# A change to a kernel

A Trainium2 kernel in Tile. Each change is traced through the code before it is run; then its result is given, and at the end why.

## The reference

~~~python
import jax, jax.numpy as jnp
from jax import lax
import numpy as np
D_MODEL = 2048
BATCH = 1
SEQ = 256
DEPTH = 2
CHUNK = 64
N_MIXERS = 2
N_HEADS = 16
HEAD_DIM = D_MODEL // N_HEADS
Q_BLOCK = 128
SGU_CHUNK = 128
SGU_WIDTH = D_MODEL
SGU_GROUPS = 16
SGU_GROUP_DIM = SGU_WIDTH // SGU_GROUPS
D_FF = 4 * D_MODEL
N_FOX = (DEPTH + 1) // 2
N_SGU = DEPTH // 2
EPS = 1e-6
NEG_INF = -1e30
kernel_name = "fox_gmlp_interleaved_hybrid"
def rmsnorm(x, g):
    xf = x.astype(jnp.float32)
    y = xf * lax.rsqrt(jnp.mean(xf * xf, axis=-1, keepdims=True) + EPS)
    return (y * g.astype(jnp.float32)).astype(x.dtype)
def forgetting_attention(h, w_in, b_f, g_q, g_k, w_out):
    B, S, _ = h.shape
    proj = h @ w_in
    q, k, v, f_logit = jnp.split(proj, [D_MODEL, 2 * D_MODEL, 3 * D_MODEL], axis=-1)
    q = q.reshape(B, S, N_HEADS, HEAD_DIM)
    k = k.reshape(B, S, N_HEADS, HEAD_DIM)
    v = v.reshape(B, S, N_HEADS, HEAD_DIM)
    q = rmsnorm(q, g_q).astype(jnp.float32) * (HEAD_DIM ** -0.5)
    k = rmsnorm(k, g_k).astype(jnp.float32)
    log_f = jax.nn.log_sigmoid((f_logit + b_f).astype(jnp.float32))
    c = jnp.cumsum(log_f, axis=1).transpose(0, 2, 1)
    outs = []
    for i in range(S // Q_BLOCK):
        q0 = i * Q_BLOCK
        kend = q0 + Q_BLOCK
        qb = q[:, q0:kend]
        kb = k[:, :kend]
        vb = v[:, :kend]
        s = jnp.einsum('bqhd,bkhd->bhqk', qb, kb)
        s = s + (c[:, :, q0:kend, None] - c[:, :, None, :kend])
        q_pos = q0 + jnp.arange(Q_BLOCK)
        k_pos = jnp.arange(kend)
        mask = k_pos[None, :] <= q_pos[:, None]
        s = jnp.where(mask[None, None], s, NEG_INF)
        p = jax.nn.softmax(s, axis=-1)
        outs.append(jnp.einsum('bhqk,bkhd->bqhd', p.astype(vb.dtype), vb))
    o = jnp.concatenate(outs, axis=1).reshape(B, S, D_MODEL)
    return o @ w_out
def spatial_gating(h, w_in, b_in, g_v, w_s, b_s, w_out):
    B, S, _ = h.shape
    uv = jax.nn.gelu(h @ w_in + b_in)
    u, v = jnp.split(uv, 2, axis=-1)
    n_chunks = S // SGU_CHUNK
    v = v.reshape(B, n_chunks, SGU_CHUNK, SGU_GROUPS, SGU_GROUP_DIM)
    v = rmsnorm(v, g_v)
    tril = jnp.tril(jnp.ones((SGU_CHUNK, SGU_CHUNK), dtype=bool))
    w_causal = jnp.where(tril[None], w_s, jnp.zeros_like(w_s))
    mixed = jnp.einsum('gts,bnsgd->bntgd', w_causal, v)
    mixed = mixed + b_s.T[None, None, :, :, None]
    gated = u * mixed.reshape(B, S, SGU_WIDTH)
    return gated @ w_out
def squared_relu_mlp(h, w1, w2):
    a = jax.nn.relu(h @ w1)
    return (a * a) @ w2
def setup_inputs(seed: int = 0) -> dict:
    key = jax.random.key(seed)
    ks = jax.random.split(key, 20)
    f32 = jnp.float32
    d_in = D_MODEL ** -0.5
    x = jax.random.normal(ks[0], (BATCH, SEQ, D_MODEL), f32)
    g_mix = 1.0 + 0.05 * jax.random.normal(ks[1], (DEPTH, D_MODEL), f32)
    g_mlp = 1.0 + 0.05 * jax.random.normal(ks[2], (DEPTH, D_MODEL), f32)
    fox_w_in = d_in * jax.random.normal(ks[3], (N_FOX, D_MODEL, 3 * D_MODEL + N_HEADS), f32)
    fox_b_f = jnp.linspace(2.0, 6.0, N_HEADS, dtype=f32)[None, :] + 0.1 * jax.random.normal(ks[4], (N_FOX, N_HEADS), f32)
    fox_g_q = 1.0 + 0.05 * jax.random.normal(ks[5], (N_FOX, HEAD_DIM), f32)
    fox_g_k = 1.0 + 0.05 * jax.random.normal(ks[6], (N_FOX, HEAD_DIM), f32)
    fox_w_out = d_in * jax.random.normal(ks[7], (N_FOX, D_MODEL, D_MODEL), f32)
    sgu_w_in = d_in * jax.random.normal(ks[8], (N_SGU, D_MODEL, 2 * SGU_WIDTH), f32)
    sgu_b_in = 0.02 * jax.random.normal(ks[9], (N_SGU, 2 * SGU_WIDTH), f32)
    sgu_g_v = 1.0 + 0.05 * jax.random.normal(ks[10], (N_SGU, SGU_GROUPS, SGU_GROUP_DIM), f32)
    sgu_w_s = 0.5 * SGU_CHUNK ** -0.5 * jax.random.normal(ks[11], (N_SGU, SGU_GROUPS, SGU_CHUNK, SGU_CHUNK), f32)
    sgu_b_s = 1.0 + 0.1 * jax.random.normal(ks[12], (N_SGU, SGU_GROUPS, SGU_CHUNK), f32)
    sgu_w_out = SGU_WIDTH ** -0.5 * jax.random.normal(ks[13], (N_SGU, SGU_WIDTH, D_MODEL), f32)
    mlp_w1 = d_in * jax.random.normal(ks[14], (DEPTH, D_MODEL, D_FF), f32)
    mlp_w2 = 0.5 * D_FF ** -0.5 * jax.random.normal(ks[15], (DEPTH, D_FF, D_MODEL), f32)
    return {"x": x, "g_mix": g_mix, "g_mlp": g_mlp,
            "fox_w_in": fox_w_in, "fox_b_f": fox_b_f, "fox_g_q": fox_g_q, "fox_g_k": fox_g_k, "fox_w_out": fox_w_out,
            "sgu_w_in": sgu_w_in, "sgu_b_in": sgu_b_in, "sgu_g_v": sgu_g_v, "sgu_w_s": sgu_w_s, "sgu_b_s": sgu_b_s, "sgu_w_out": sgu_w_out,
            "mlp_w1": mlp_w1, "mlp_w2": mlp_w2}
def reference(x, g_mix, g_mlp, fox_w_in, fox_b_f, fox_g_q, fox_g_k, fox_w_out,
              sgu_w_in, sgu_b_in, sgu_g_v, sgu_w_s, sgu_b_s, sgu_w_out, mlp_w1, mlp_w2):
    for i in range(DEPTH):
        h = rmsnorm(x, g_mix[i])
        j = i // N_MIXERS
        if i % N_MIXERS == 0:
            x = x + forgetting_attention(h, fox_w_in[j], fox_b_f[j], fox_g_q[j], fox_g_k[j], fox_w_out[j])
        else:
            x = x + spatial_gating(h, sgu_w_in[j], sgu_b_in[j], sgu_g_v[j], sgu_w_s[j], sgu_b_s[j], sgu_w_out[j])
        h = rmsnorm(x, g_mlp[i])
        x = x + squared_relu_mlp(h, mlp_w1[i], mlp_w2[i])
    return x
_drawn_inputs = setup_inputs
def setup_inputs(seed=0):
    import zlib
    import numpy as np
    out = dict(_drawn_inputs(seed))
    spreads = {}
    factors = {'fox_g_q': 3.941, 'fox_g_k': 4.481, 'sgu_b_in': 5.017, 'sgu_g_v': 6.966}
    for name, (base, spread) in spreads.items():
        noise = np.random.default_rng([zlib.crc32(name.encode()), seed]).standard_normal(out[name].shape)
        drawn = base * np.exp(spread * noise) if base else spread * noise
        out[name] = __import__('jax').numpy.asarray(drawn.astype(out[name].dtype))
    for name, factor in factors.items():
        out[name] = (out[name] * factor).astype(out[name].dtype)
    return out
~~~

## The kernel

This version passes the check below. Parts that the changes do not touch are left out, as marked.

~~~python
from contextlib import ExitStack
import concourse.bass as bass
import concourse.tile as tile
from concourse import mybir
from concourse.masks import make_identity
F32 = mybir.dt.float32
F32R = mybir.dt.float32r
AF = mybir.ActivationFunctionType
ALU = mybir.AluOpType
AX = mybir.AxisListType
P = 128
D = 2048
S = 256
NT = S // P
KB = D // P
HEADS = 16
HD = D // HEADS
DFF = 4 * D
NSL = 512
GH = 4
EPS = 1e-6
NEG_INF = -1e30
C_GMIX0, C_GMLP0, C_GMIX1, C_GMLP1 = 0, 16, 32, 48
# ... lines 24 to 52 stand in the diff
            self.nc.scalar.copy(out=hi[:, sl], in_=self.staged[i][:, sl])
    def split_lo(self, i):
        if i >= len(self.halves):
            return
        st, hi = self.staged[i], self.split[i][0]
        lo = self.split[i][1] = self.p_split.tile([P, HALF], F32R, name="w_lo")
        for sl in self.pieces(i):
            self.nc.vector.tensor_tensor(out=lo[:, sl], in0=st[:, sl], in1=hi[:, sl].bitcast(F32), op=ALU.subtract)
    def pieces(self, i):
        n = 2 if i < 2 else 1
        w = HALF // n
        return [slice(j * w, (j + 1) * w) for j in range(n)]
    def at(self, step, fn):
        self.tasks.setdefault(step, []).append(fn)
    def unit_x(self, chunks, opnd, done, by_token=False):
        nc = self.nc
        acc = []
        for c, src in enumerate(chunks):
            for h in range(2):
                i = len(self.halves)
                self.halves.append(src[:, h * HALF:(h + 1) * HALF])
                def work(i=i, k0=c * 4 + h * 2):
                    if not acc:
                        acc.extend(self.acc() for _ in range(NT))
                    hi, lo = self.split[i]
                    o = getattr(self, opnd)
                    order = [(k, t) for k in range(2) for t in range(NT)]
                    if by_token and k0 == KB - 2:
                        order.sort(key=lambda kt: kt[1])
                    for k, t in order:
                        kb = k0 + k
                        ws = slice(k * NSL, (k + 1) * NSL)
                        xh = o[:, kb, 0, t * P:(t + 1) * P]
                        xl = o[:, kb, 1, t * P:(t + 1) * P]
                        nc.tensor.matmul(out=acc[t], lhsT=xh, rhs=hi[:, ws], start=(kb == 0), stop=False)
                        nc.tensor.matmul(out=acc[t], lhsT=xh, rhs=lo[:, ws], start=False, stop=False)
                        nc.tensor.matmul(out=acc[t], lhsT=xl, rhs=hi[:, ws], start=False, stop=(kb == KB - 1))
                self.steps.append(work)
        last = len(self.steps) - 1
        self.at(last, lambda: done(acc, last))
        return last
    def mm_w(self, i, acc, kb, opnd):
        nc = self.nc
        hi, lo = self.split[i]
        o = getattr(self, opnd)
        ws = slice((kb % 8) * P, (kb % 8 + 1) * P)
        nc.tensor.matmul(out=acc, lhsT=hi[:, ws], rhs=o[:, kb, :, :].rearrange("p a s -> p (a s)"),
                         start=(kb == 0), stop=False)
        nc.tensor.matmul(out=acc[:, 0:S], lhsT=lo[:, ws], rhs=o[:, kb, 0, :], start=False, stop=(kb == KB - 1))
    def chunk_w(self, src, opnd, done):
        i = len(self.halves)
        self.halves += [src[:, 0:HALF], src[:, HALF:]]
        acc = []
        for h in range(2):
            def work(h=h):
                if not acc:
                    acc.append(self.acc())
                for kb in range(8 * h, 8 * h + 8):
                    self.mm_w(i + h, acc[0], kb, opnd)
            self.steps.append(work)
# ... lines 113 to 138 stand in the diff
        return self.p_aux.tile([P, NSL], F32, name="aux")
    def rsqrt(self, ss, n, inv, name):
        nc = self.nc
        v = self.small.tile([P, n], F32, name=name + "_v")
        r = self.small.tile([P, n], F32, name=name)
        nc.vector.tensor_scalar(out=v, in0=ss, scalar1=inv, scalar2=EPS, op0=ALU.mult, op1=ALU.add)
# ... lines 145 to 151 stand in the diff
        tot = self.small.tile([P, NT], F32, name="tot_" + key)
        self.nc.vector.tensor_reduce(out=tot, in_=ss, axis=AX.X, op=ALU.add)
        self.r[key] = self.rsqrt(tot, NT, 1.0 / D, "r_" + key)
    def h_init(self, i):
        for k in (2 * i, 2 * i + 1):
            self.put_scaled(self.xT[:, k * S:(k + 1) * S], C_GMIX0, k)
    def put_scaled(self, src, gcol, kb):
        nc = self.nc
        g = self.par[:, gcol + kb:gcol + kb + 1]
        hi, lo = self.H[:, kb, 0, :], self.H[:, kb, 1, :]
        nc.scalar.activation(out=hi, in_=src, func=AF.Copy, scale=g)
        nc.vector.scalar_tensor_tensor(out=lo, in0=src, scalar=g, in1=hi.bitcast(F32), op0=ALU.mult, op1=ALU.subtract)
    def put_parts(self, src, hi, lo):
        nc = self.nc
        nc.scalar.copy(out=hi, in_=src)
        nc.vector.tensor_tensor(out=lo, in0=src, in1=hi.bitcast(F32), op=ALU.subtract)
    def residual(self, n, acc, scale, out=False):
        nc = self.nc
        for t in range(NT):
            w = NSL // 2 if out and n == 3 else NSL
            for a in range(0, NSL, w):
                c0 = n * NSL + a
                xs, part = self.x[:, t, c0:c0 + w], acc[t][:, a:a + w]
                if scale is None:
                    nc.vector.tensor_tensor(out=xs, in0=part, in1=xs, op=ALU.add)
                else:
                    nc.vector.scalar_tensor_tensor(out=xs, in0=part, scalar=scale[:, t:t + 1], in1=xs,
                                                   op0=ALU.mult, op1=ALU.add)
                if out:
                    nc.sync.dma_start(out=self.out[t * P:(t + 1) * P, c0:c0 + w], in_=xs)
    def next_norm(self, n, step, gcol, key):
        nc = self.nc
        if n == 0:
            self.ss[key] = self.small.tile([P, NT, 4], F32, name="ss_" + key)
        for t in range(NT):
            self.square_sum(self.ss[key], t, n)
        def transposes():
            for i in range(2):
                ps = self.aux()
                for j in range(2):
                    f0 = (4 * n + 2 * i + j) * P
                    for t in range(NT):
                        nc.tensor.transpose(out=ps[:, j * S + t * P:j * S + (t + 1) * P],
                                            in_=self.x[:, t, f0:f0 + P], identity=self.ident)
                for j in range(2):
                    self.put_scaled(ps[:, j * S:(j + 1) * S], gcol, 4 * n + 2 * i + j)
            if n == 3:
                self.total_rsqrt(self.ss[key], key)
        return transposes
    def fox(self):
        nc, ins = self.nc, self.ins
        last = {}
        for g in range(4):
            for w in range(3):
                u = g * 3 + w
                src = [ins["fox_in"][u * 4 + c] for c in range(4)]
                done = (lambda acc, step, g=g, w=w: self.fox_qk(g, w, acc, step)) if w < 2 else (
                    lambda acc, step, g=g: self.fox_v(g, acc, step))
# ... lines 210 to 228 left out
    def alloc_a(self):
        self.A = self.p_a.tile([P, KB, 2, S], F32R, name="A")
# ... lines 231 to 241 left out
    def fox_f(self):
# ... lines 243 to 249 left out
        def parts():
# ... lines 251 to 253 left out
        def products():
            ps = self.aux()
# ... lines 256 to 260 left out
        def by_token():
            ps = self.zf = self.aux()
# ... lines 263 to 289 left out
    def fox_c(self):
# ... lines 291 to 293 left out
        ps = self.aux()
# ... lines 295 to 316 left out
    def fox_qk(self, g, w, acc, step):
# ... lines 318 to 333 left out
        def transposes():
            for hp in range(2):
                ps = self.aux()
# ... lines 337 to 355 left out
    def fox_scores(self, g, hp):
# ... lines 357 to 359 left out
        p0, p1 = self.aux(), self.aux()
# ... lines 361 to 374 left out
    def fox_softmax(self, g):
        nc, s = self.nc, self.s
        parts = (slice(0, P), slice(P, P + S))
# ... lines 378 to 392 left out
    def fox_pT(self, g, hp):
# ... lines 394 to 396 left out
        for h in (2 * hp, 2 * hp + 1):
            ps = self.aux()
            for b in range(3):
                nc.tensor.transpose(out=ps[:, b * P:(b + 1) * P], in_=self.s[:, h, b * P:(b + 1) * P],
                                    identity=self.ident)
            nc.scalar.copy(out=self.pT[:, h, :], in_=ps[:, 0:S + P])
    def fox_av(self, g, hp):
        nc = self.nc
        ps = self.aux()
        for j in range(2):
            h = 2 * hp + j
            nc.tensor.matmul(out=ps[:, j * S:(j + 1) * S], lhsT=self.v[:, 0, h * HD:(h + 1) * HD],
                             rhs=self.pT[:, h, 0:S], start=True, stop=False)
            nc.tensor.matmul(out=ps[:, j * S + P:(j + 1) * S], lhsT=self.v[:, 1, h * HD:(h + 1) * HD],
                             rhs=self.pT[:, h, S:S + P], start=False, stop=True)
        kb = g * GH + 2 * hp
        src = ps.rearrange("p (h s) -> p h s", s=S)
        self.put_parts(src, self.A[:, kb:kb + 2, 0, :], self.A[:, kb:kb + 2, 1, :])
    def out_proj(self, name, gcol, key):
        for n in range(4):
            def done(acc, step, n=n):
                self.residual(n, acc, None)
# ... lines 419 to 466 stand in the diff
    def sgu_load(self):
        nc = self.nc
        self.end_mix()
        self.sg = self.mix()
        self.wsT = self.sg.tile([P, 16, P], F32, name="wsT")
        nc.sync.dma_start(out=self.wsT, in_=self.ins["sgu_ws"])
# ... lines 473 to 489 stand in the diff
        bv = self.sg.tile([P, NSL], F32, name="bv")
        bs = self.sg.tile([P, 4, P], F32, name="bs")
        nc.scalar.dma_start(out=bv, in_=self.ins["sgu_bv"][n])
        nc.scalar.dma_start(out=bs, in_=self.ins["sgu_bs"][n])
        v = self.sg.tile([P, NT, 4, HD], F32, name="v_sg")
        sq = self.sg.tile([P, NT, 4, HD], F32, name="v_sq")
        for t in range(NT):
            vt = v[:, t].rearrange("p g d -> p (g d)")
            nc.vector.scalar_tensor_tensor(out=vt, in0=acc[t], scalar=r[:, t:t + 1], in1=bv, op0=ALU.mult,
                                           op1=ALU.add)
            nc.scalar.activation(out=vt, in_=vt, func=AF.Gelu_apprx_tanh)
        ss = self.small.tile([P, NT * 4], F32, name="ss_v")
        v8, sq8 = v.rearrange("p t g d -> p (t g) d"), sq.rearrange("p t g d -> p (t g) d")
        def norm1():
            nc.vector.tensor_tensor(out=sq8, in0=v8, in1=v8, op=ALU.mult)
            nc.vector.tensor_reduce(out=ss, in_=sq8, axis=AX.X, op=ALU.add)
            self.rv = self.rsqrt(ss, NT * 4, 1.0 / HD, "r_v")
        def norm2():
            nc.vector.tensor_tensor(out=sq8, in0=v8, in1=self.rv.unsqueeze(2).broadcast_to([P, NT * 4, HD]),
                                    op=ALU.mult)
        def mix():
            for gp in range(2):
                ps = self.aux()
                for j in range(2):
                    g = 2 * gp + j
                    for t in range(NT):
                        nc.tensor.matmul(out=ps[:, j * S + t * P:j * S + (t + 1) * P], lhsT=sq[:, t, g, :],
                                         rhs=self.wsT[:, 4 * n + g, :], start=True, stop=True)
                for j in range(2):
                    g = 2 * gp + j
                    gv = self.par[:, C_GV + 4 * n + g:C_GV + 4 * n + g + 1]
                    nc.vector.scalar_tensor_tensor(
                        out=self.mixT[:, 4 * n + g, :].rearrange("p (t s) -> p t s", t=NT),
                        in0=ps[:, j * S:(j + 1) * S].rearrange("p (t s) -> p t s", t=NT), scalar=gv,
                        in1=bs[:, g, :].unsqueeze(1).broadcast_to([P, NT, P]), op0=ALU.mult, op1=ALU.add)
        self.at(step + 1, norm1)
        self.at(step + 3, norm2)
# ... lines 527 to 533 stand in the diff
        nc.vector.tensor_tensor(out=a, in0=a, in1=self.rb, op=ALU.mult)
        def gelu():
            nc.scalar.activation(out=a, in_=a, func=AF.Gelu_apprx_tanh, bias=self.par[:, C_BU + kb:C_BU + kb + 1])
        def gate():
            nc.vector.tensor_tensor(out=a, in0=a, in1=self.mixT[:, kb, :], op=ALU.mult)
        def parts():
            self.put_parts(a, self.A[:, kb, 0, :], self.A[:, kb, 1, :])
        self.at(step + 1, gelu)
        self.at(step + 2, gate)
        self.at(step + 3, parts)
    def run(self):
        tc, nc, ins = self.tc, self.nc, self.ins
        with ExitStack() as ctx:
            pool = lambda name, bufs, **kw: ctx.enter_context(tc.tile_pool(name=name, bufs=bufs, **kw))
            const = pool("const", 1)
            self.p_stage = pool("stage", STAGE_BUFS)
            self.p_split = pool("split", SPLIT_BUFS)
            self.small = pool("small", 1)
            self.tmp = pool("tmp", 2)
            dram = pool("dram", 1, space=bass.MemoryType.DRAM)
            self.p_acc = pool("acc", 4, space=bass.MemoryType.PSUM)
            self.p_aux = pool("aux", 4, space=bass.MemoryType.PSUM)
            self.p_a = pool("a", 1)
            mix = ctx.enter_context(ExitStack())
            self.mix = lambda: mix.enter_context(tc.tile_pool(name="mix", bufs=1))
            self.end_mix = mix.close
            self.att = self.mix()
            self.ss, self.r = {}, {}
            self.H = const.tile([P, KB, 2, S], F32R, name="H")
            self.x = const.tile([P, NT, D], F32, name="x_res")
            self.par = const.tile([P, N_PAR], F32, name="par")
            self.c_dram = dram.tile([HEADS, S], F32, name="c_dram")
            self.ident = const.tile([P, P], F32, name="ident")
            self.tri = const.tile([P, P], F32, name="tri")
# ... lines 568 to 573 stand in the diff
            self.sgu()
            self.mlp(1, "mlp1", None, None)
            with tc.manual_schedule():
                nc.gpsimd.dma_start(out=self.par, in_=ins["par"])
                xT = self.xT = self.p_a.tile([P, 2 * KB * S], F32, name="A")
# ... lines 579 to 585 stand in the diff
                warm = self.aux()
                for i in range(4):
                    nc.tensor.matmul(out=warm[:, 0:2 * P], lhsT=self.UO[:, 0:P], rhs=self.UO, start=True, stop=True)
                make_identity(nc, self.ident)
                nc.gpsimd.memset(self.tri, 0.0)
                nc.gpsimd.affine_select(out=self.tri, in_=self.tri, compare_op=ALU.is_ge, fill=NEG_INF, base=0,
# ... lines 592 to 598 stand in the diff
                    self.split_hi(i)
                    self.split_lo(i)
                nc.vector.tensor_scalar(out=self.gq, in0=self.par[:, C_GQ:C_GQ + 1], scalar1=float(HD) ** -0.5,
                                        scalar2=None, op0=ALU.mult)
                self.split_hi(SPLIT_AHEAD)
# ... lines 604 to 614 stand in the diff
                        fn()
                    i += 1
def _x_chunks(w):
    n = w.shape[1] // NSL
    v = w.reshape(4, 4, P, n, NSL).transpose(3, 0, 2, 1, 4)
    return v.reshape(n * 4, P, 4 * NSL)
# ... lines 621 to 626 stand in the diff
    wi = i["fox_w_in"][0]
    qkv = wi[:, :3 * D].reshape(D, 3, 4, NSL).transpose(0, 2, 1, 3).reshape(D, 3 * D)
    sw, sb = i["sgu_w_in"][0], i["sgu_b_in"][0]
    par = [cols(i["g_mix"][0]), cols(i["g_mlp"][0]), cols(i["g_mix"][1]), cols(i["g_mlp"][1]),
           cols(i["fox_g_q"][0]), cols(i["fox_g_k"][0]), cols(i["sgu_g_v"][0]), cols(sb[:D]),
           np.broadcast_to(i["fox_b_f"][0], (P, HEADS))]
    x = i["x"][0]
    a = {
        "x": x.reshape(NT, P, D).transpose(1, 0, 2).reshape(P, NT * D),
        "xT": x.T.reshape(KB, P, S).transpose(1, 0, 2).reshape(P, KB * S),
        "par": np.concatenate(par, axis=1),
        "fox_in": _x_chunks(qkv),
# ... lines 639 to 645 stand in the diff
        "sgu_ws": i["sgu_w_s"][0].transpose(2, 0, 1),
        "sgu_bv": np.broadcast_to(sb[D:].reshape(4, 1, NSL), (4, P, NSL)),
        "sgu_bs": np.broadcast_to(i["sgu_b_s"][0].reshape(4, 1, 4, P), (4, P, 4, P)),
    }
    return {k: np.ascontiguousarray(v) for k, v in a.items()}
def kernel(**inputs):
    import numpy as np
    import concourse.bacc as bacc
    from concourse.bass_utils import run_bass_kernel_spmd
    laid = _lay_out({k: np.asarray(v) for k, v in inputs.items()})
    nc = bacc.Bacc("TRN2", target_bir_lowering=False, num_devices=1)
    arrays, ins = {}, {}
    for name, a in laid.items():
        arrays[f"in_{name}"] = a
        ins[name] = nc.dram_tensor(f"in_{name}", a.shape, mybir.dt.from_np(a.dtype), kind="ExternalInput").ap()
    out = nc.dram_tensor("out_0", (S, D), F32, kind="ExternalOutput").ap()
    with tile.TileContext(nc) as tc:
        Build(tc, ins, out).run()
    r = run_bass_kernel_spmd(nc, [arrays], core_ids=[0])
    return r.results[0]["out_0"].reshape(1, S, D)
~~~

## The check

Each version is built for the chip and then run in the instruction-level simulator with its race detector on. The run must end, and the outputs must be finite and agree with the reference within bounds. A version can fail by a data race, a semaphore race, a deadlock, NaN or inf, wrong values, a read of memory that it has not written, or a refusal by the build. The simulator fills memory that was never written with NaN and refuses most reads of bytes that still belong to an earlier tile. Tile gives a tile its slot at its first write; tiles of one tag take their slots in the order in which the code first writes them, while other ready work may be reordered; a deadlock over slots is found when the kernel is built.

## Change 1, to the kernel above

~~~diff
--- before.py
+++ after.py
@@ -24,29 +24,39 @@
 C_GQ, C_GK, C_GV, C_BU, C_BF = 64, 65, 66, 82, 98
 N_PAR = 114
 HALF = 1024
-STAGE_BUFS = 6
-SPLIT_BUFS = 6
+STAGE_BUFS = 4
+SPLIT_BUFS = 4
 SPLIT_AHEAD = 3
 LOAD_AHEAD = SPLIT_AHEAD + STAGE_BUFS - 1
+MC = 8
+UNITS = (2, 2, 2, 2, 2, 2, 2, 1)
+DMA_SUMS = True
 class Build:
     def __init__(self, tc, ins, out):
         self.tc, self.nc, self.ins, self.out = tc, tc.nc, ins, out
         self.halves = []
         self.steps = []
+        self.sums = {}
+        self.quads = {}
         self.tasks = {}
         self.split = {}
         self.staged = {}
     def load(self, i):
-        if i >= len(self.halves) or i in self.staged:
+        if i >= len(self.halves) or i in self.staged or callable(self.halves[i]):
             return
         st = self.p_stage.tile([P, HALF], F32, name="w_stage")
         self.staged[i] = st
         src = self.halves[i]
         for sl in self.pieces(i):
             self.nc.sync.dma_start(out=st[:, sl], in_=src[:, sl])
+    def sum_up(self, i):
+        for fn in self.sums.get(i, ()):
+            fn()
     def split_hi(self, i):
         if i >= len(self.halves):
             return
+        if callable(self.halves[i]):
+            self.staged[i] = self.halves[i]()
         hi = self.p_split.tile([P, HALF], F32R, name="w_hi", bufs=SPLIT_BUFS + 1)
         self.split[i] = [hi, None]
         for sl in self.pieces(i):
@@ -113,26 +123,6 @@
         last = len(self.steps) - 1
         self.at(last, lambda: done(acc[0], last))
         return last
-    def pair_w(self, srcs, opnd, dones):
-        i = len(self.halves)
-        for src in srcs:
-            self.halves += [src[:, 0:HALF], src[:, HALF:]]
-        acc = []
-        def run(parts):
-            def work():
-                if not acc:
-                    acc.extend(self.acc() for _ in range(2))
-                for c, a, b in parts:
-                    for kb in range(a, b):
-                        self.mm_w(i + 2 * c + kb // 8, acc[c], kb, opnd)
-            self.steps.append(work)
-        run([(0, 0, 8)])
-        run([(0, 8, 12), (1, 0, 4)])
-        run([(1, 4, 12)])
-        run([(0, 12, 16), (1, 12, 16)])
-        last = len(self.steps) - 1
-        for c in range(2):
-            self.at(last, lambda c=c: dones[c](acc[c], last))
     def acc(self):
         return self.p_acc.tile([P, NSL], F32, name="acc")
     def aux(self):
@@ -145,7 +135,7 @@
         nc.gpsimd.tensor_tensor(out=r, in0=v, in1=self.mhalf[:, 0:n], op=ALU.pow)
         return r
     def square_sum(self, ss, t, n):
-        junk = self.tmp.tile([P, NSL], F32, name="junk", bufs=1)
+        junk = self.tmp.tile([P, 2, S], F32, name="m_a").rearrange("p a s -> p (a s)")
         self.nc.scalar.activation(out=junk, in_=self.x[:, t, n * NSL:(n + 1) * NSL], func=AF.Square,
                                   accum_out=ss[:, t, n:n + 1])
     def total_rsqrt(self, ss, key):
@@ -419,48 +409,252 @@
                 tr = self.next_norm(n, step, gcol, key)
                 self.at(step + (2 if n < 3 else 1), tr)
             self.unit_x([self.ins[name][n * 4 + c] for c in range(4)], "A", done)
+    def pair_w3(self, srcs, done, late=False):
+        nc = self.nc
+        i = len(self.halves)
+        acc = []
+        index = {}
+        def run(parts, new):
+            for c, h in new:
+                index[c, h] = len(self.halves)
+                self.halves.append(srcs[c][:, h * HALF:(h + 1) * HALF])
+            def work():
+                if not acc:
+                    if late:
+                        acc.extend(self.acc()[:, 0:S] for _ in range(2))
+                    else:
+                        bank = self.acc()
+                        acc.extend((bank[:, 0:S], bank[:, S:2 * S], bank))
+                for c, a, b in parts:
+                    for kb in range(a, b):
+                        hi, lo = self.split[index[c, kb // 8]]
+                        ws = slice((kb % 8) * P, (kb % 8 + 1) * P)
+                        xh, xl = self.H[:, kb, 0, :], self.H[:, kb, 1, :]
+                        nc.tensor.matmul(out=acc[c], lhsT=hi[:, ws], rhs=xh, start=(kb == 0), stop=False)
+                        nc.tensor.matmul(out=acc[c], lhsT=hi[:, ws], rhs=xl, start=False, stop=False)
+                        nc.tensor.matmul(out=acc[c], lhsT=lo[:, ws], rhs=xh, start=False, stop=(kb == KB - 1))
+            self.steps.append(work)
+        if late:
+            run([(0, 0, 8)], [(0, 0)])
+            yield
+            run([(0, 8, 12), (1, 0, 4)], [(0, 1)])
+            yield
+            run([(1, 4, 12)], [(1, 0)])
+            yield
+            run([(0, 12, 16), (1, 12, 16)], [(1, 1)])
+        else:
+            for c in range(2):
+                for h in range(2):
+                    run([(c, 8 * h, 8 * h + 8)], [(c, h)])
+                    if (c, h) != (1, 1):
+                        yield
+        self.at(len(self.steps) - 1, lambda: done(acc))
+        yield
+    def relu2(self, c, p):
+        nc = self.nc
+        rb2 = self.rb.unsqueeze(1).broadcast_to([P, 2, S])
+        def done(acc):
+            a = self.tmp.tile([P, 2, S], F32, name="m_a")
+            if len(acc) == 3:
+                nc.vector.scalar_tensor_tensor(out=a, in0=acc[2].rearrange("p (b s) -> p b s", s=S), scalar=0.0, in1=rb2,
+                                               op0=ALU.max, op1=ALU.mult)
+            else:
+                for j in range(2):
+                    nc.vector.scalar_tensor_tensor(out=a[:, j, :], in0=acc[j], scalar=0.0, in1=self.rb,
+                                                   op0=ALU.max, op1=ALU.mult)
+            nc.scalar.activation(out=a, in_=a, func=AF.Square)
+            o = self.A[:, 8 * (c % 2) + 2 * p:8 * (c % 2) + 2 * p + 2, :, :]
+            self.put_parts(a, o[:, :, 0, :], o[:, :, 1, :])
+            if self.by_sums(c, 0) or self.by_sums(c, 1):
+                self.quarter_sums(c, p, a)
+        return done
+    def quarter_sums(self, c, p, a):
+        nc = self.nc
+        s = self.sp.tile([P, 4, P], F32, name="sums")
+        a11, a21, a12, a22 = a[:, 0, 0:P], a[:, 0, P:S], a[:, 1, 0:P], a[:, 1, P:S]
+        nc.vector.tensor_tensor(out=s[:, 0], in0=a22, in1=a21, op=ALU.subtract)
+        nc.vector.scalar_tensor_tensor(out=s[:, 1], in0=s[:, 0], scalar=-1.0, in1=a11, op0=ALU.mult, op1=ALU.subtract)
+        nc.vector.tensor_tensor(out=s[:, 2], in0=a11, in1=a21, op=ALU.subtract)
+        nc.vector.tensor_tensor(out=s[:, 3], in0=a12, in1=s[:, 1], op=ALU.add)
+        o = self.SC[:, c % 2, p, :, :, :]
+        self.put_parts(s, o[:, :, 0, :], o[:, :, 1, :])
+    def token_r(self, key):
+        nc = self.nc
+        r = self.r[key]
+        dg = self.tmp.tile([P, 2, S], F32, name="m_a")[:, 0, :]
+        for t in range(NT):
+            nc.vector.tensor_scalar(out=dg[:, t * P:(t + 1) * P], in0=self.ident, scalar1=r[:, t:t + 1], scalar2=None,
+                                    op0=ALU.mult)
+        ps = self.aux()
+        nc.tensor.matmul(out=ps[:, 0:S], lhsT=self.UO[:, P:2 * P], rhs=dg, start=True, stop=True)
+        nc.scalar.copy(out=self.rb, in_=ps[:, 0:S])
+    def add_x(self, t, n, bank, op=ALU.add, out=False):
+        for a in range(0, NSL, NSL // 2 if out == 2 else NSL):
+            w = NSL // 2 if out == 2 else NSL
+            xs = self.x[:, t, n * NSL + a:n * NSL + a + w]
+            self.nc.vector.tensor_tensor(out=xs, in0=xs, in1=bank[:, a:a + w], op=op)
+            if out:
+                self.nc.sync.dma_start(out=self.out[t * P:(t + 1) * P, n * NSL + a:n * NSL + a + w], in_=xs)
+    def w2_quad(self, l, c, n, q):
+        return self.ins["w2"][((l * MC + c) * 4 + n) * 2 + q]
+    def sum_unit(self, l, c, u):
+        nc = self.nc
+        n0, n1 = 2 * u, 2 * u + 1
+        bank, quad = {}, {}
+        first, last = {}, {}
+        def blk(q, t):
+            def get(k):
+                b = 8 * (c % 2) + 2 * k + q
+                return self.A[:, b, 0, t * P:(t + 1) * P], self.A[:, b, 1, t * P:(t + 1) * P]
+            return get
+        def summed(n):
+            return lambda k: (self.SC[:, c % 2, k, n, 0, :], self.SC[:, c % 2, k, n, 1, :])
+        plan = (("p1", "Q", 0, "b11", blk(0, 0), ((0, n0, ALU.add),)),
+                ("p3", "C12", 0, "b22", summed(3), ((0, n1, ALU.add),)),
+                ("p2", "C11", 0, "b21", blk(1, 0), ((0, n0, ALU.add),)),
+                ("p6", "Q", 1, "b22", summed(1), ((1, n0, ALU.add),)),
+                ("p7", "R", 0, "b11", summed(2), ((1, n1, ALU.subtract),)),
+                ("p5", "Q", 2, "b12", summed(0), ((0, n1, ALU.subtract), (1, n1, ALU.subtract))),
+                ("p4", "R", 1, "b21", blk(1, 1), ((1, n0, ALU.add),)))
+        for name, bname, before, b, x, adds in plan:
+            for j in range(2):
+                i = len(self.halves)
+                self.halves.append(lambda b=b, j=j: quad[b][:, j * HALF:(j + 1) * HALF])
+                def work(i=i, j=j, bname=bname, before=before, x=x):
+                    if bname not in bank:
+                        bank[bname] = self.aux() if bname in "QR" else self.acc()
+                    hi, lo = self.split[i]
+                    for k in range(2):
+                        xh, xl = x(2 * j + k)
+                        ws = slice(k * NSL, (k + 1) * NSL)
+                        for m, (s, w) in enumerate(((xh, hi), (xh, lo), (xl, hi))):
+                            nc.tensor.matmul(out=bank[bname], lhsT=s, rhs=w[:, ws], start=(before == j == k == m == 0),
+                                             stop=(j == k == 1 and m == 2), skip_group_check=True)
+                self.steps.append(work)
+                step = len(self.steps) - 1
+                first.setdefault(name, step)
+                last[name] = step
+                if j == 1:
+                    for t, n, op in adds:
+                        self.at(step + 1, lambda t=t, n=n, op=op, bname=bname: self.add_x(t, n, bank[bname], op))
+                yield
+        def load(b, n, q):
+            t = quad[b] = self.sp.tile([P, 2 * HALF], F32, name=b)
+            nc.sync.dma_start(out=t, in_=self.w2_quad(l, c, n, q))
+            if b == "b12" and DMA_SUMS:
+                nc.gpsimd.dma_start(out=t, in_=self.w2_quad(l, c, n0, 0), accum_op=ALU.add)
+        ahead = dict(b11=9, b22=9, b21=9, b12=13)
+        for b, n, q, use, free in (("b11", n0, 0, "p1", "p7"), ("b22", n1, 1, "p3", "p6"), ("b21", n0, 1, "p2", "p4"),
+                                   ("b12", n1, 0, "p2", "p5")):
+            step = max(first[use] - SPLIT_AHEAD - ahead[b], self.free.get(b, 0), 0)
+            self.quads.setdefault(step, []).append(lambda b=b, n=n, q=q: load(b, n, q))
+            self.free[b] = last[free] - SPLIT_AHEAD + 1
+        def sums(o, x, y, op):
+            return lambda: nc.vector.tensor_tensor(out=quad[o], in0=quad[x], in1=quad[y], op=op)
+        def dma_sum(o, x):
+            return lambda: nc.gpsimd.dma_start(out=quad[o], in_=quad[x], accum_op=ALU.add)
+        t2 = first["p6"] - 1
+        if not DMA_SUMS:
+            self.sums.setdefault(t2 - 2, []).append(sums("b12", "b12", "b11", ALU.add))
+        self.sums.setdefault(t2, []).append(sums("b22", "b22", "b12", ALU.add))
+        self.sums.setdefault(first["p7"] - 1, []).append(sums("b11", "b22", "b11", ALU.subtract))
+        if DMA_SUMS:
+            self.sums.setdefault(t2 + 1, []).append(dma_sum("b21", "b22"))
+        else:
+            self.sums.setdefault(first["p4"] - 1, []).append(sums("b21", "b21", "b22", ALU.add))
+        assert t2 > last["p3"] and t2 + 1 > last["p2"]
+    def plain_unit(self, l, c, u, out=False):
+        nc = self.nc
+        for n in (2 * u, 2 * u + 1):
+            acc = []
+            for q in range(2):
+                for h in range(2):
+                    i = len(self.halves)
+                    self.halves.append(self.w2_quad(l, c, n, q)[:, h * HALF:(h + 1) * HALF])
+                    def work(i=i, q=q, h=h, acc=acc, n=n):
+                        if not acc:
+                            acc.extend(self.acc() for _ in range(NT))
+                        hi, lo = self.split[i]
+                        order = [(k, t) for k in range(2) for t in range(NT)]
+                        if out and n == 3 and q == h == 1:
+                            order.sort(key=lambda kt: kt[1])
+                        for k, t in order:
+                            b = 8 * (c % 2) + 2 * (2 * h + k) + q
+                            xh, xl = (self.A[:, b, a, t * P:(t + 1) * P] for a in range(2))
+                            ws = slice(k * NSL, (k + 1) * NSL)
+                            for m, (s, w) in enumerate(((xh, hi), (xh, lo), (xl, hi))):
+                                nc.tensor.matmul(out=acc[t], lhsT=s, rhs=w[:, ws], start=(q == h == k == m == 0),
+                                                 stop=(q == h == k == 1 and m == 2))
+                    self.steps.append(work)
+                    if (q, h) == (1, 1):
+                        step = len(self.steps) - 1
+                        def done(acc=acc, n=n, step=step):
+                            for t in range(NT):
+                                self.add_x(t, n, acc[t], out=out and (2 if n == 3 else 1))
+                            self.ended(n, step)
+                        self.at(step, done)
+                    yield
+    def by_sums(self, c, u):
+        return UNITS[c] > u
+    def second(self, l, c, out):
+        for u in range(2):
+            if self.by_sums(c, u):
+                yield from self.sum_unit(l, c, u)
+            else:
+                yield from self.plain_unit(l, c, u, out)
+    def first(self, l, c):
+        for p in range(4):
+            b = (l * MC + c) * 8 + 2 * p
+            yield from self.pair_w3([self.ins["w1"][b], self.ins["w1"][b + 1]], self.relu2(c, p), late=c == p == 0)
+    @staticmethod
+    def merge(a, na, b, nb):
+        i = j = 0
+        while i < na or j < nb:
+            if j >= nb or (i < na and i * nb <= j * na):
+                next(a)
+                i += 1
+            else:
+                next(b)
+                j += 1
+        for g in (a, b):
+            assert next(g, None) is None
     def mlp(self, l, key, gcol, nkey):
-        nc, ins = self.nc, self.ins
-        w1, w2 = ins["w1"], ins["w2"]
-        def relu2(kb):
-            def done(acc, step):
-                part = self.tmp.tile([P, S], F32, name="m_part")
-                a = self.tmp.tile([P, S], F32, name="m_a")
-                nc.scalar.copy(out=part, in_=acc[:, S:2 * S])
-                nc.vector.tensor_tensor(out=a, in0=acc[:, 0:S], in1=part, op=ALU.add)
-                nc.vector.scalar_tensor_tensor(out=a, in0=a, scalar=0.0, in1=a, op0=ALU.max, op1=ALU.mult)
-                self.put_parts(a, self.A[:, kb, 0, :], self.A[:, kb, 1, :])
-            return done
-        def square_r():
-            r = self.r[key]
-            r2 = self.small.tile([P, NT], F32, name="r2_" + key)
-            nc.vector.tensor_tensor(out=r2, in0=r, in1=r, op=ALU.mult)
-            self.r2 = r2
-        for c in range(4):
-            src = [w1[(l * 4 + c) * 16 + j] for j in range(16)]
-            j = 0
-            if c == 0:
-                self.pair_w(src[0:2], "H", [relu2(0), relu2(1)])
-                self.at(len(self.steps) + 2, square_r)
-                j = 2
-            for kb in range(j, 16):
-                self.chunk_w(src[kb], "H", relu2(kb))
-            for n in range(4):
-                def done(acc, step, n=n, c=c):
-                    self.residual(n, acc, self.r2, out=c == 3 and nkey is None)
-                    if c < 3 or nkey is None:
-                        return
-                    self.at(step + 2, self.next_norm(n, step, gcol, nkey))
-                u = ((l * 4 + c) * 4 + n) * 4
-                self.unit_x([w2[u + i] for i in range(4)], "A", done, by_token=nkey is None and c == 3 and n == 3)
+        s0 = len(self.steps)
+        self.free = dict.fromkeys(("b11", "b12", "b21", "b22"), s0 + 1)
+        def begin():
+            self.end_mix()
+            self.sp = self.mix()
+            self.SC = self.sp.tile([P, 2, 4, 4, 2, P], F32R, name="SC")
+        self.at(s0, begin)
+        self.at(s0 + 2, lambda: self.token_r(key))
+        def ended(n, step):
+            if nkey is not None:
+                self.at(step + 2, self.next_norm(n, step, gcol, nkey))
+        self.ended = lambda n, step: None
+        for _ in self.first(l, 0):
+            pass
+        for c in range(MC):
+            n2 = sum(14 if self.by_sums(c, u) else 8 for u in range(2))
+            g2 = self.second(l, c, c == MC - 1 and nkey is None)
+            if c < MC - 1:
+                self.merge(self.first(l, c + 1), 16, g2, n2)
+                continue
+            for j in range(n2):
+                next(g2)
+            assert next(g2, None) is None
+            e = len(self.steps) - 1
+            self.at(e - 8, lambda: setattr(self, "ended", ended))
+            if self.by_sums(c, 0) and nkey is not None:
+                for n in range(2):
+                    self.at(e - 5 + n, lambda n=n, e=e: self.at(e - 3 + n, self.next_norm(n, 0, gcol, nkey)))
     def sgu(self):
         nc, ins = self.nc, self.ins
         s0 = len(self.steps)
-        self.at(s0 - 20, self.sgu_load)
+        self.at(s0 - 11, self.sgu_load)
         for n in range(4):
             self.unit_x([ins["sgu_v"][n * 4 + c] for c in range(4)], "H",
                         lambda acc, step, n=n: self.sgu_v(n, acc, step))
-        self.at(s0 + 14, self.sgu_rb)
+        self.at(s0 + 14, lambda: self.token_r("mix1"))
         for kb in range(16):
             self.chunk_w(ins["sgu_u"][kb], "H", lambda acc, step, kb=kb: self.sgu_u(kb, acc, step))
         self.out_proj("sgu_out", C_GMLP1, "mlp1")
@@ -473,17 +667,6 @@
         self.mixT = self.sg.tile([P, 16, S], F32, name="mixT")
         nc.vector.tensor_tensor(out=self.wsT, in0=self.wsT,
                                 in1=self.UO[:, 0:P].unsqueeze(1).broadcast_to([P, 16, P]), op=ALU.mult)
-    def sgu_rb(self):
-        nc = self.nc
-        r = self.r["mix1"]
-        dg = self.tmp.tile([P, S], F32, name="diag_r", bufs=1)
-        for t in range(NT):
-            nc.vector.tensor_scalar(out=dg[:, t * P:(t + 1) * P], in0=self.ident, scalar1=r[:, t:t + 1], scalar2=None,
-                                    op0=ALU.mult)
-        ps = self.aux()
-        nc.tensor.matmul(out=ps[:, 0:S], lhsT=self.UO[:, P:2 * P], rhs=dg, start=True, stop=True)
-        self.rb = self.sg.tile([P, S], F32, name="rb")
-        nc.scalar.copy(out=self.rb, in_=ps[:, 0:S])
     def sgu_v(self, n, acc, step):
         nc = self.nc
         r = self.r["mix1"]
@@ -527,7 +710,7 @@
         self.at(step + 5, mix)
     def sgu_u(self, kb, acc, step):
         nc = self.nc
-        part = self.tmp.tile([P, S], F32, name="m_part")
+        part = self.tmp.tile([P, 2, S], F32, name="m_a")[:, 0, :]
         a = self.sg.tile([P, S], F32, name="u_a", bufs=3)
         nc.scalar.copy(out=part, in_=acc[:, S:2 * S])
         nc.vector.tensor_tensor(out=a, in0=acc[:, 0:S], in1=part, op=ALU.add)
@@ -568,6 +751,7 @@
             self.UO = const.tile([P, 2 * P], F32, name="UO")
             self.mhalf = const.tile([P, 8], F32, name="mhalf")
             self.gq = const.tile([P, 1], F32, name="gq")
+            self.rb = const.tile([P, S], F32, name="rb")
             self.fox()
             self.out_proj("fox_out", C_GMLP0, "mlp0")
             self.mlp(0, "mlp0", C_GMIX1, "mix1")
@@ -579,7 +763,8 @@
                 for i in range(KB // 2):
                     sl = slice(2 * i * S, 2 * (i + 1) * S)
                     nc.sync.dma_start(out=xT[:, sl], in_=ins["xT"][:, sl])
-                    self.load(i)
+                    if i < STAGE_BUFS:
+                        self.load(i)
                 nc.gpsimd.memset(self.UO, 1.0)
                 nc.gpsimd.memset(self.mhalf, -0.5)
                 nc.scalar.copy(out=self.gq, in_=self.mhalf[:, 0:1])
@@ -592,7 +777,7 @@
                                         pattern=[[-1, P]], channel_multiplier=1)
                 nc.gpsimd.affine_select(out=self.UO[:, 0:P], in_=self.UO[:, 0:P], compare_op=ALU.is_ge, fill=0.0,
                                         base=0, pattern=[[1, P]], channel_multiplier=-1)
-                for i in range(KB // 2, LOAD_AHEAD):
+                for i in range(STAGE_BUFS, LOAD_AHEAD):
                     self.load(i)
                 for i in range(SPLIT_AHEAD):
                     self.h_init(i)
@@ -604,11 +789,14 @@
                 i = 0
                 while i < len(self.steps) or any(s >= i for s in self.tasks):
                     self.now = i
+                    for fn in self.quads.get(i, ()):
+                        fn()
                     self.load(i + LOAD_AHEAD)
                     if i + SPLIT_AHEAD < KB // 2:
                         self.h_init(i + SPLIT_AHEAD)
+                    self.split_lo(i + SPLIT_AHEAD)
+                    self.sum_up(i + SPLIT_AHEAD + 1)
                     self.split_hi(i + SPLIT_AHEAD + 1)
-                    self.split_lo(i + SPLIT_AHEAD)
                     if i < len(self.steps):
                         self.steps[i]()
                     for fn in self.tasks.get(i, ()):
@@ -621,6 +809,10 @@
 def _w_chunks(w):
     n = w.shape[1] // P
     return w.reshape(KB, P, n, P).transpose(2, 1, 0, 3).reshape(n, P, KB * P)
+def _quads(w):
+    v = w.reshape(MC, 4, 2, P, 4, NSL).transpose(0, 4, 2, 3, 1, 5)
+    import numpy as np
+    return np.reshape(v, (MC * 8, P, 4 * NSL))
 def _lay_out(i):
     import numpy as np
     cols = lambda a: np.reshape(a, (-1, P)).T
@@ -639,7 +831,7 @@
         "fox_f": wi[:, 3 * D:].reshape(KB, P, HEADS).transpose(1, 0, 2).reshape(P, KB * HEADS),
         "fox_out": _x_chunks(i["fox_w_out"][0]),
         "w1": np.concatenate([_w_chunks(w) for w in i["mlp_w1"]]),
-        "w2": np.concatenate([_x_chunks(w) for l in i["mlp_w2"] for w in l.reshape(4, D, D)]),
+        "w2": np.concatenate([_quads(w) for w in i["mlp_w2"]]),
         "sgu_v": _x_chunks(sw[:, D:]),
         "sgu_u": _w_chunks(sw[:, :D]),
         "sgu_out": _x_chunks(i["sgu_w_out"][0]),
~~~

### Trace

1. The diff, in order.
- Constants: `STAGE_BUFS` and `SPLIT_BUFS` go 6 to 4. `w_hi` has 5 slots, `w_lo` 4, `w_stage` 4, and `LOAD_AHEAD` is 6.
- `load`, `split_hi`, `sum_up`: a half may be a callable returning a slice of a quad tile.
- `pair_w` is removed. `square_sum` junk moves to tag `m_a` (2 slots of 2 KiB).
- `pair_w3`, `relu2`, `quarter_sums`, `token_r`: H, A, SC, `rb`, acc banks.
- `sum_unit`: seven products in banks Q and R (aux), C11 and C12 (acc), with quads b11 to b22.
- `plain_unit`, `merge`, `mlp`: order of work, pool `mix` reopened for SC.
- `sgu`: load at `s0 - 11`; `sgu_rb` replaced by `token_r`; `m_part` replaced by `m_a`.
- `run`: `rb` in const, load guards, `split_lo` before `sum_up` and `split_hi`. Layout: `_quads`.

2. Is the seven-product algebra right? From `quarter_sums`: s0 = X22-X21, s1 = X21-X22-X11, s2 = X11-X21, s3 = X12+s1. The weights: b12 = W12+W11 (accumulating DMA), then b22 = S = W22+W12+W11, b11 = b22-b11 = W22+W12, b21 = W21+S.
Y11 = P1+P2 = X11W11+X12W21.
Q after p5 = X11W11+s1·S+s0(W11+W12) = (X21-X22-X11)W22-X11W12. Y12 = s3·W22-Q = X12W22+X11W12.
Y21 = (P1+P6)+(P7+P4) = X21W11+X22W21.
Y22 = -P7-Q = X21W12+X22W22. All four are exact.

3. Do the block indices agree? `_quads` splits F as c·1024+k·256+q·128+p and yields index (c·4+n)·2+q, as `w2_quad` reads. `relu2` writes blocks `8*(c%2)+2p` and the next one; `blk` reads `8*(c%2)+2k+q`. Half j holds k = 2j, 2j+1, matching `x(2*j + k)`. `w1` block (l·8+c)·8+2p runs in F order.

4. Is Q read at the right moments? Order: p1, p3, p2, p6, p7, p5, p4, two steps each. Q's p1 value is added at last(p1)+1, before p6; its p6 value at last(p6)+1, before p5. R's p7 value is added at last(p7)+1, before p4. Only `before == 0` starts a bank. By the Trainium skill's PSUM page a synchronised read in mid-group is allowed, and no second start occurs in that bank.

5. Two column groups share `bank` in the non-late pair. Group 1's start comes after group 0's kb 15. The start clears bits, not data, so columns 0:S survive. The late pair interleaves its groups but takes two banks.

6. Are quads altered before their old value is split? `sums[t2]` runs at iteration t2-4. p3's last `split_lo` runs at last(p3)-3 and stands before `sum_up` in the iteration; the assert gives t2 > last(p3). b21 is altered at iteration t2-3, against p2's last split at last(p2)-3, also asserted. p6's `split_hi` runs at first(p6)-4, one after the b22 sum at first(p6)-5. b11's sum at first(p7)-5 precedes the `split_hi` at first(p7)-4.

7. Are quads reloaded too early? b22 reloads at last(p6)-2 at the earliest. Its last readers are p6's last `split_lo` at last(p6)-3 and the b11 sum at first(p7)-5; merged spacing is at most 2 because nb (28) exceeds na (16), so that sum too is at most last(p6)-3. b12 is reloaded at last(p5)-2, after its last split at last(p5)-3. Closed.

8. Do four lo slots carry the late pair? With base s, half s+1 is read at steps s+1 and s+3. Iteration s+2 runs `split_lo(s+5)` while lo s+1 to s+4 are live. If it needed lo s+1's slot, VectorE would wait for step s+3 on TensorE. The `token_r` matmul, traced at s+2 before that step, needs `dg`, traced behind the split on VectorE: a cycle.

9. Which slot does it need? Tile takes slots from a free pool. Half s+2 (c=1, kb 0 to 7) is last read at step s+2, `run([(1, 4, 12)]`, before the `token_r` matmul. Its slot frees without any later VectorE work. `w_hi` s+6 likewise takes the slot of s+2. At iteration s+3, lo s+6 and hi s+7 wait for step s+3, whose TensorE predecessors need only `dg`, already ahead of them. No cycle under a free pool; a strict rotation would close one.

10. May a tile be requested before its slot's last reader is traced? The startup already does this: before the change loads 6 and 7 had six slots before any split was traced. Now loads 4 and 5 do so with four. The xT DMAs precede them on the sync queue, so the splits they await can proceed.

11. Is `rb` written in time? `total_rsqrt` for mlp runs at s0, `token_r` at s0+2, the first `relu2` at s0+3. H blocks 12 to 15 are written at s0 and first read at s0+2. The scaling max(acc,0)·rb, then Square, equals the reference, since the row scale is positive.

12. Is the pool closed over live data? In layer 0 the last chunk has 14+8 steps, so the sum unit covers s0-22 to s0-9. p5, the last SC reader, ends at s0-11; `sgu_load` is a task after that step. p4 reads A, and its b21 splits end at iteration s0-12. Layer 1's quads load no sooner than s0+1, after `begin`.

13. The norm: p4 ends at e-8 and adds at e-7; `next_norm(0)` runs at e-5 and creates `ss`. n=2 follows at e-4, n=3 at e with transposes at e+2, which is s0+1 of the next part. H block 12 is read at s0+6.

14. Space in the MLP phase, bytes per partition: H 32768, x 16384, par about 480, ident and tri 1024, UO 1024, rb 1024, mhalf and gq 64: 52768. A 32768, stage 16384, split 36864, `m_a` 4096: 142880. SC 32768, sums 2048, four quads 32768: 210464. Against about 208 KiB, about 2,400 remain. Printed small tiles take some hundreds; small or tmp tiles in left-out lines cannot be added.

15. Operand legality: the accumulating DMAs go out on gpsimd, as the Trainium skill's DMA page requires, and have equal dtypes. Sync load and accumulate touch one tile, so Tile orders them. No new VectorE operation takes two PSUM inputs, and no gpsimd compute touches PSUM.

16. Weighing: algebra, indices and in-place timing close. The riskiest access is the late read of half s+1 with four lo slots, closed by `run([(1, 4, 12)]`, which frees half s+2 first; a rotating slot order would make it a deadlock. Second is the tight space. The forecast is a pass.

Verdict before the run: it passes the check (chance of passing: 66 in 100).

### Result

The version produced NaN or inf.

~~~text
output 0 (1, 256, 2048): relative error nan (under 2e-2 is asked for); farthest at (0, 0, 0): nan for -0.5664291381835938; 262144 of 524288 elements are not finite
~~~

## Trying a fix

The message puts NaN in 262144 of 524288 elements of output 0, exactly half, the farthest being row 0, column 0. 262144 is 256 tokens times 1024 columns. For `c == MC - 1` in layer 1, `UNITS[7]` is 1, so `second` runs `sum_unit` for columns 0 to 1023 and `plain_unit` for the rest. Only `plain_unit` receives `out`. `sum_unit` calls `add_x(t, n, bank[bname], op)`, whose `out` defaults to False, so the residual changes in SBUF but no DMA stores those columns; DRAM keeps its initial NaN. The change set this off by routing the first unit of the last chunk through `sum_unit`. A repair has to store each token and column block after its last addition: p2 ends (0, n0), p5 ends (0, n1) and (1, n1), p4 ends (1, n0). Storing there keeps the seven-product unit and stores no partial sum.

~~~diff
--- before.py
+++ after.py
@@ -498,5 +498,5 @@
     def w2_quad(self, l, c, n, q):
         return self.ins["w2"][((l * MC + c) * 4 + n) * 2 + q]
-    def sum_unit(self, l, c, u):
+    def sum_unit(self, l, c, u, out=False):
         nc = self.nc
         n0, n1 = 2 * u, 2 * u + 1
@@ -536,6 +536,7 @@
                 last[name] = step
                 if j == 1:
+                    end = out and name in ("p2", "p5", "p4")
                     for t, n, op in adds:
-                        self.at(step + 1, lambda t=t, n=n, op=op, bname=bname: self.add_x(t, n, bank[bname], op))
+                        self.at(step + 1, lambda t=t, n=n, op=op, bname=bname, end=end: self.add_x(t, n, bank[bname], op, out=end))
                 yield
         def load(b, n, q):
@@ -600,5 +601,5 @@
         for u in range(2):
             if self.by_sums(c, u):
-                yield from self.sum_unit(l, c, u)
+                yield from self.sum_unit(l, c, u, out)
             else:
                 yield from self.plain_unit(l, c, u, out)
~~~

Four stores of 128 by 512 elements supply exactly the missing 262144; `plain_unit` supplies the rest. `end` is bound per product, and no later addition touches a stored block. The stores add no tile and no bank. On the sync queue the additions that they wait for have weight loads traced earlier, so no cycle arises. The other half was finite, which speaks for the upstream path, but NaN may have hidden a wrong value. A pass is likely. Chance of passing: 90 in 100.

The patched version passed the check.

The run confirms that the four added stores complete the output: the patched version passed, though it was not run on a chip. The patch cures the fault, and no overlap or part of the change is given up. Both edits that carry `out` and the `end` edit were tested together, so the choice of p2, p5 and p4 has no run of its own. The printed code shows no other place to mend.

## Why change 1 failed

An output element has its result in DRAM only if a DMA stores it after its last update; by the stated rule of the check, the simulator fills memory that was never written with NaN. The old kernel was protected by `self.residual(n, acc, self.r2, out=c == 3 and nkey is None)`, which ran for all four n.

A chip would be harmed too: the code issues no write for half of the result, so the output buffer would keep whatever it held there (not run).

The trace in hindsight. No step followed the result to DRAM. Step 1 lists `sum_unit` and `plain_unit` without noticing that only the second takes `out`. Step 2 proves the algebra in `self.x` and stops before the stores. Step 12 walks the last chunk of layer 0 only, where `nkey` is set and nothing is stored. The same walk for layer 1 meets `yield from self.sum_unit(l, c, u)` beside `yield from self.plain_unit(l, c, u, out)`.

Step 11 is also wrong in a detail: H blocks 12 to 15 are first read at s0+3 by `run([(0, 12, 16), (1, 12, 16)], [(1, 1)])`; step s0+2 reads blocks 4 to 11. Its conclusion survives. The space sum in step 14 recounts to 210464 bytes. The slot order and tight space weighed in step 16 were not the reported failure, and the patched version passed with the late pair and the pools unchanged.

To carry over. When a change replaces the routine that also stored the output with several routines, list for the last layer which one stores each output column range, and check that the ranges add up to the whole output.
